# A change to a kernel

A Trainium2 kernel in Tile. Each change is traced through the code before it is run; then its result is given, and at the end why.

## The inputs

From the reference program:

~~~python
D_MODEL = 1024
BATCH = 1
SEQ = 4096
DEPTH = 1
CHUNK = 64
D_MIX = D_MODEL
SB_WIDTH = D_MIX // 2
SB_HEADS = 8
SB_HEAD_DIM = SB_WIDTH // SB_HEADS
SB_BLOCK = 128
HG_WIDTH = D_MIX - SB_WIDTH
HG_EXPAND = 128
HG_HEADS = HG_WIDTH // HG_EXPAND
PLE_DIM = 256
N_GROUPS = 4
EXPERTS_PER_GROUP = 8
N_EXPERTS = N_GROUPS * EXPERTS_PER_GROUP
TOP_K = 2
D_EXPERT = D_MODEL // 2
EPS = 1e-6
IN_COLS = 3 * SB_WIDTH + 4 * HG_WIDTH
kernel_name = "hymba_sb_hgrn2_hmoe_ple"
_drawn_inputs = setup_inputs
def setup_inputs(seed: int = 0) -> dict:
    key = jax.random.key(seed)
    ks = jax.random.split(key, 20)
    f32 = jnp.float32
    def nrm(k, shape, scale):
        return jax.random.normal(k, shape, f32) * scale
    def gain(k, shape):
        return 1.0 + 0.01 * jax.random.normal(k, shape, f32)
    return {
        "x": nrm(ks[0], (BATCH, SEQ, D_MODEL), 1.0),
        "p": nrm(ks[1], (DEPTH, BATCH, SEQ, PLE_DIM), 1.0),
        "attn_norm_w": gain(ks[2], (DEPTH, D_MODEL)),
        "w_in": nrm(ks[3], (DEPTH, D_MODEL, IN_COLS), D_MODEL ** -0.5),
        "sb_norm_w": gain(ks[4], (DEPTH, SB_WIDTH)),
        "hg_lower_bounds": nrm(ks[5], (DEPTH + 1, HG_WIDTH), 0.5),
        "hg_norm_w": gain(ks[6], (DEPTH, HG_WIDTH)),
        "w_out": nrm(ks[7], (DEPTH, D_MIX, D_MODEL), D_MIX ** -0.5),
        "ffn_norm_w": gain(ks[8], (DEPTH, D_MODEL)),
        "w_group_router": nrm(ks[9], (DEPTH, D_MODEL, N_GROUPS), D_MODEL ** -0.5),
        "b_group_router": nrm(ks[10], (DEPTH, N_GROUPS), 0.01),
        "w_expert_router": nrm(ks[11], (DEPTH, D_MODEL, N_EXPERTS), D_MODEL ** -0.5),
        "b_expert_router": nrm(ks[12], (DEPTH, N_EXPERTS), 0.01),
        "w_exp_gate": nrm(ks[13], (DEPTH, N_EXPERTS, D_MODEL, D_EXPERT), D_MODEL ** -0.5),
        "w_exp_up": nrm(ks[14], (DEPTH, N_EXPERTS, D_MODEL, D_EXPERT), D_MODEL ** -0.5),
        "w_exp_down": nrm(ks[15], (DEPTH, N_EXPERTS, D_EXPERT, D_MODEL), D_EXPERT ** -0.5),
        "ple_norm_w": gain(ks[16], (DEPTH, D_MODEL)),
        "w_ple_proj": nrm(ks[17], (DEPTH, PLE_DIM, D_MODEL), PLE_DIM ** -0.5),
        "w_ple_gate": nrm(ks[18], (DEPTH, D_MODEL, D_MODEL), D_MODEL ** -0.5),
        "final_norm_w": gain(ks[19], (D_MODEL,)),
    }
def setup_inputs(seed=0):
    import zlib
    import numpy as np
    out = dict(_drawn_inputs(seed))
    spreads = {}
    factors = {'attn_norm_w': 3.569,
     'sb_norm_w': 14.101,
     'hg_norm_w': 6.247,
     'ffn_norm_w': 3.826,
     'b_group_router': 5.013,
     'b_expert_router': 13.23,
     'ple_norm_w': 64.0,
     'final_norm_w': 32.209}
    for name, (base, spread) in spreads.items():
        noise = np.random.default_rng([zlib.crc32(name.encode()), seed]).standard_normal(out[name].shape)
        drawn = base * np.exp(spread * noise) if base else spread * noise
        out[name] = __import__('jax').numpy.asarray(drawn.astype(out[name].dtype))
    for name, factor in factors.items():
        out[name] = (out[name] * factor).astype(out[name].dtype)
    return out
~~~

## The kernel

This version passes the check below. Parts that the changes do not touch are left out, as marked.

~~~python
from contextlib import ExitStack
import concourse.bass as bass
import concourse.tile as tile
from concourse import mybir
from concourse.masks import make_identity
F32 = mybir.dt.float32
F32R = mybir.dt.float32r
BF = mybir.dt.bfloat16
I32 = mybir.dt.int32
U8 = mybir.dt.uint8
AF = mybir.ActivationFunctionType
OP = mybir.AluOpType
# ... lines 13 to 16 left out
T = 4096
# ... lines 18 to 64 left out
BPC = CH // P
# ... lines 66 to 125 left out
def mix_phase(tc, nc, x, xt, anw, w_in, lbd, mix, qd, kd, vd, atd, C, flag, wp, atp, next_weights, filler):
    with tc.tile_pool(name="gw", bufs=1) as gw, tc.tile_pool(name="r4", bufs=3) as r4p, \
            tc.tile_pool(name="l6", bufs=2) as l6, tc.tile_pool(name="l4", bufs=2) as l4, \
            tc.tile_pool(name="v2", bufs=6) as v2, tc.tile_pool(name="tm", bufs=2) as tm, \
            tc.tile_pool(name="sm", bufs=1) as sm, \
            tc.tile_pool(name="pj", bufs=2, space=PSUM) as pj, tc.tile_pool(name="ptp", bufs=2, space=PSUM) as ptp, \
            tc.tile_pool(name="pz", bufs=2, space=PSUM) as pz, tc.tile_pool(name="po", bufs=2, space=PSUM) as po:
# ... lines 133 to 142 left out
        def prep(c):
# ... lines 144 to 161 left out
            def spread_r():
                ps = ptp.tile([P, CH], F32, name="xrb", tag="tp", padded_shape=[P, 512])
                for b in range(BPC):
                    s = slice(b * P, (b + 1) * P)
# ... lines 166 to 231 left out
        before = gw.tile([P, 2, P], BF, name="amask")
# ... lines 233 to 244 left out
        for j in range(2):
            other = slice((1 - j) * HD, (2 - j) * HD)
            nc.vector.tensor_scalar(QL[j][other].rearrange("p a (b t) -> p (a b) t", t=P), C["id"][other].rearrange("p (o t) -> p o t", o=1)
                                    .broadcast_to([HD, 8, P]), 0.0, None, op0=OP.mult)
# ... lines 249 to 252 left out
        def level_mask(B, j=None):
# ... lines 254 to 287 left out
        def tok_major(at, wkey, b, part):
# ... lines 289 to 291 left out
            s = slice(b * P, (b + 1) * P)
# ... lines 293 to 295 left out
        def col_major(at, wkey, j, part):
# ... lines 297 to 299 left out
            s = slice(j * P, (j + 1) * P)
# ... lines 301 to 304 left out
        def proj_a(c):
# ... lines 306 to 318 left out
                        nc.vector.tensor_scalar(t[:, pr:pr + 2, 0:P], C["id"].rearrange("p (o t) -> p o t", o=1)
                                                .broadcast_to([P, 2, P]), 0.0, None, op0=OP.mult)
            def qk(key, pr, part):
# ... lines 322 to 330 left out
                for j in range(2):
                    own, other = slice(j * HD, (j + 1) * HD), slice((1 - j) * HD, (2 - j) * HD)
# ... lines 333 to 346 left out
        def attn(c):
            S = {}
            def zz(h):
# ... lines 350 to 352 left out
                for b in range(BPC):
                    q = slice(b * P, (b + 1) * P)
# ... lines 355 to 377 left out
                    nc.tensor.transpose(pt[:, j, :], S[h][:, j * P:(j + 1) * P], C["id"])
# ... lines 379 to 428 left out
        def proj_b(hp, c):
# ... lines 430 to 440 left out
            def begin():
# ... lines 442 to 448 left out
                Q[key].update(f=t[:, 0], q=t[:, 1], S=s.rearrange("p h (c t) -> p (h c) t", t=P), kh=u[:, 0], qg=u[:, 1])
            def qf(j, h, part):
                if j == 1 and h == 0 and part == 0:
                    begin()
                o = col_major(at, f"qf{hp}", 2 * j + h, part)
                if part == 1:
                    q = Q[key]
                    hh = 2 * hp + h
                    sg = tm.tile([P, 512], F32, name="sp", tag="sp")[:, 0:CH]
                    nc.scalar.activation(sg, o, AF.Sigmoid)
                    if j == 1:
                        f = q["f"][:, h, :]
                        nc.scalar.activation(f, sg, AF.Identity, scale=oml[:, hh:hh + 1], bias=lb[:, hh:hh + 1])
                        nc.scalar.activation(q["kh"][:, h, :], f, AF.Copy, scale=-1.0, bias=1.0)
                    else:
                        nc.vector.tensor_tensor(q["q"][:, h, :], o, sg, op=OP.mult)
                        nc.vector.tensor_tensor(q["qg"][:, h, :], q["q"][:, h, :], q["f"][:, h, :], op=OP.mult)
            st = [lambda j=j, h=h, part=part: qf(j, h, part) for j in (1, 0) for h in range(2) for part in range(2)]
            return st + [lambda b=b, part=part: ig(b, part) for b in range(BPC) for part in range(4)]
        def rec(hp, c):
            key = (hp, c)
            q = Q[key]
            S = {}
            G = 2 * BPC
            def gs(t):
                return t.rearrange("p h (c t) -> p (h c) t", t=P)
            def parts(li):
                t = tm.tile([P, 512], F32, name="on", tag="on")
                n = 512
                if li < 0:
                    nc.vector.tensor_tensor(t, q["kh"].rearrange("p h t -> p (h t)"), q["q"].rearrange("p h t -> p (h t)"), op=OP.mult)
                elif li == 0:
                    n = 256
                    k, v = (w.rearrange("p h (n two) -> p (h n) two", two=2) for w in (q["kh"], q["qg"]))
                    nc.vector.tensor_tensor(t[:, 0:n], k[:, :, 0], v[:, :, 1], op=OP.mult)
                else:
                    k, v = (w.rearrange("p h (n two b) -> p (h n) two b", two=2, b=2) for w in (q["kh"], q["qg"]))
                    for j in range(2):
                        nc.vector.tensor_tensor(t.rearrange("p (j n b) -> p j n b", j=2, b=2)[:, j], v[:, :, 1, :],
                                                k[:, :, 0, j:j + 1].broadcast_to([P, 128, 2]), op=OP.mult)
                S["p", li] = t[:, 0:n]
            def split(li):
                t = S["p", li]
                n = t.shape[1]
                h, l = (tm.tile([P, 512], F32R, name=m, tag=m, bufs=TB.get(m)) for m in (("sn", "sp"), ("aTs", "a"))[li > 0])
                nc.scalar.activation(h[:, 0:n], t, AF.Copy)
                nc.vector.tensor_tensor(l[:, 0:n], t, h[:, 0:n].bitcast(F32), op=OP.subtract)
                S["p", li] = h[:, 0:n], l[:, 0:n]
            def narrow(li):
                h, l = S["p", li]
                n = h.shape[1]
                d = pz.tile([P, 512], F32, name="dg", tag="z")[:, 0:n]
                nc.tensor.matmul(d, Q["ones"], h, start=True, stop=False)
                nc.tensor.matmul(d, Q["ones"], l, start=False, stop=True)
                if li < 0:
                    nc.vector.tensor_tensor(q["S"], d.rearrange("p (g t) -> p g t", t=P),
                                            C["id"].rearrange("p (o t) -> p o t", o=1).broadcast_to([P, G, P]), op=OP.mult)
                    return
                B = LEV[li]
                sv = q["S"].rearrange("p g (n two b) -> p g n two b", two=2, b=B)[:, :, :, 1, :]
                for j in range(li + 1):
                    nc.vector.copy_predicated(sv, masks[li + j], d[:, j * 256:(j + 1) * 256].rearrange("p (g n b) -> p g n b", g=G, b=B))
            def grow(li):
                B = LEV[li]
                N2 = 2 * CH // (2 * B)
                tv = q["f"].rearrange("p h (n two b) -> p (h n) two b", two=2, b=B)[:, :, :, 0]
                qf = q["qg"].rearrange("p h (n two b) -> p (h n) two b", two=2, b=B)
                kf = q["kh"].rearrange("p h (n two b) -> p (h n) two b", two=2, b=B)
                nc.vector.tensor_tensor(qf[:, :, 1, :], qf[:, :, 1, :], tv[:, :, 0:1].broadcast_to([P, N2, B]), op=OP.mult)
                eng = nc.gpsimd if li > 1 else nc.vector
                eng.tensor_tensor(kf[:, :, 0, :], kf[:, :, 0, :], tv[:, :, 1:2].broadcast_to([P, N2, B]), op=OP.mult)
                if li < 6:
                    nc.vector.tensor_tensor(tv[:, :, 0], tv[:, :, 0], tv[:, :, 1], op=OP.mult)
                else:
                    S["T"] = sm.tile([P, N2], F32, name="hT", tag="hT")
                    nc.vector.tensor_tensor(S["T"], tv[:, :, 0], tv[:, :, 1], op=OP.mult)
            def lev(li):
                B = LEV[li]
                n = 64 // B
                d = pz.tile([P, 2 * G, n, B], F32, name="lev", tag="z")[:, 0:G]
# ... lines 529 to 538 stand in the diff
                    for i, s in own:
                        nc.tensor.matmul(d[s, g, i, :], gs(q["kh"])[:, g, s], qv[:, g, i, 1, :], start=True, stop=True)
                grow(li)
                for i, s in own:
                    nc.vector.tensor_copy(sv[s, :, i, :], d[s, :, i, :])
            def khT():
                pt = ptp.tile([P, G, P], F32, name="khT", tag="tp")
                for g in range(G):
                    nc.tensor.transpose(pt[:, g, :], gs(q["kh"])[:, g, :], C["id"])
                S["kt"] = tm.tile([P, G, P], F32, name="a", tag="a", bufs=TB["a"])
                nc.scalar.activation(S["kt"], pt, AF.Copy)
            def out(j):
                if j == 0:
                    S["o"] = po.tile([P, BPC, 2, P], F32, name="o", tag="o")
                o = S["o"]
                u = pz.tile([P, 4, P], F32, name="u", tag="z")
                for h in range(2):
                    v = Q[key, "v", j][:, h * P:(h + 1) * P]
                    g = h * BPC + j
                    nc.tensor.matmul(o[:, j, h, :], q["S"][:, g, :], v, start=True, stop=False)
                    nc.tensor.matmul(u[:, h, :], S["kt"][:, g, :], v, start=True, stop=True)
                    nc.tensor.matmul(o[:, j, h, :], gs(q["qg"])[:, g, :], Q["state"][:, 2 * hp + h, :], start=False, stop=True)
                for h in range(2):
                    g = h * BPC + j
                    nc.vector.scalar_tensor_tensor(Q["state"][:, 2 * hp + h, :], Q["state"][:, 2 * hp + h, :], S["T"][:, g:g + 1],
                                                   u[:, h, :], op0=OP.mult, op1=OP.add)
            def norm1():
                sq = tm.tile([P, 512], F32, name="on", tag="on")
                nc.scalar.activation(sq, S["o"].rearrange("p a b c -> p (a b c)"), AF.Square)
                ms = sm.tile([P, 4], F32, name="hms", tag="hms")
                nc.vector.tensor_reduce(ms, sq.rearrange("p (a d) -> p a d", a=4), axis=AX.X, op=OP.add)
                S["r"] = sm.tile([P, 4], F32, name="hrs", tag="hrs")
                rsqrt_newton(nc, sm, S["r"], ms, 1.0 / P, EPS, "hnr", nc.gpsimd)
            def norm2():
                on = tm.tile([P, BPC, 2, P], F32, name="on", tag="on")
                nc.vector.tensor_tensor(on.rearrange("p a b c -> p (a b) c"), S["o"].rearrange("p a b c -> p (a b) c"),
                                        S["r"].rearrange("p (h o) -> p h o", o=1).broadcast_to([P, 4, P]), op=OP.mult)
                for j in range(BPC):
                    onf = on[:, j].rearrange("p b c -> p (b c)")
                    nc.vector.tensor_tensor(onf, onf, Q[key, "v", j][:, 256:512], op=OP.mult)
                    r0 = c * CH + j * P
                    nc.sync.dma_start(mix[r0:r0 + P, 512 + hp * 256:512 + (hp + 1) * 256], onf)
            st = [lambda li=li: lev(li) for li in range(2, 7)] + [khT] + [lambda j=j: out(j) for j in range(BPC)] + [norm1] + [norm2]
            early = [lambda: parts(-1), lambda: parts(0), lambda: (split(-1), split(0)), lambda: grow(0), lambda: parts(1),
                     lambda: split(1), lambda: narrow(-1), lambda: narrow(0), lambda: grow(1), lambda: narrow(1)]
            if (hp, c) == (0, 0):
                early = [early[i] for i in (0, 1, 2, 3, 6, 7, 4, 5, 8, 9)]
                at = FIRST
            else:
                at = EARLY
            at = list(zip(at, early)) + list(zip(LATE, st))
            return turns(at, 3)
        pmx = sm.tile([P, 1], F32, name="pmx")
        def flag_max():
            nc.vector.tensor_reduce(pmx, pcar.rearrange("p b c -> p (b c)"), axis=AX.X, op=OP.max)
        def final_flag():
            pt = ptp.tile([P, P], F32, name="pmt", tag="tp")
            nc.tensor.transpose(pt[0:1, :], pmx, C["id"])
            nc.vector.tensor_reduce(pmx[0:1, :], pt[0:1, :], axis=AX.X, op=OP.max)
            nc.vector.tensor_scalar(flag, pmx[0:1, :], 0.0, None, op0=OP.is_gt)
        jobs = [("A", 0, c) for c in range(NCH)] + [("B", hp, c) for hp in range(2) for c in range(NCH)]
        def spread(st, lo, hi):
            return [(lo + (hi - lo) * (i + 0.5) / len(st), f) for i, f in enumerate(st)]
        last = NCH - 1
        late, behind = [], [[]]
        for i, (kind, hp, c) in enumerate(jobs):
            sides = [behind.pop(0)]
            main = proj_a(c) if kind == "A" else proj_b(hp, c)
            now, *after = ([], *attn(c)) if kind == "A" else rec(hp, c)
            sides.append(now)
            behind = [sum(v, []) for v in zip_longest(behind, after, fillvalue=[])]
            if not i:
                sides.append(spread(wq, 0.02, 0.35))
            if i + 1 < len(jobs):
                nk, _, n_c = jobs[i + 1]
                if nk == "A":
                    sides.append(prep(n_c))
                    if n_c + 1 < NCH:
                        sides.append([(XLOAD, lambda n_c=n_c: xload(n_c + 1))])
                else:
# ... lines 619 to 667 left out
def phase_a_general(tc, nc, mix, qd, kd, vd, C, R, first):
    flag = nc.values_load(R["aflag"][0:1, 0:1], min_val=0, max_val=1)
    with tc.If(flag > 0):
        with tc.For_i(0, T // P, 1) as iv, tc.tile_pool(name="gw", bufs=1) as gw, tc.tile_pool(name="gs", bufs=2) as gs, \
                tc.tile_pool(name="gp", bufs=2, space=PSUM) as gp:
# ... lines 673 to 683 left out
            def block(r0, diag):
                n = "d" if diag else "j"
                k = gs.tile([HD, NH, P], F32, name="gk" + n, tag="gk" + n)
                nc.sync.dma_start(k, kd.rearrange("(h d) t -> d h t", d=HD)[:, :, bass.ds(r0, P)])
                v = gs.tile([P, NH * HD], F32, name="gv" + n, tag="gv" + n)
                nc.sync.dma_start(v, vd[bass.ds(r0, P), :])
                for h in range(NH):
# ... lines 691 to 694 left out
                    sn = gs.tile([P, P], F32, name="gsn" + n, tag="gsn" + n)
                    sp = gs.tile([P, P], F32, name="gsp" + n, tag="gsp" + n)
                    nc.scalar.activation(sn, z, AF.Sigmoid, scale=-0.125)
                    nc.scalar.activation(sp, z, AF.Sigmoid, scale=0.125)
                    pt = gs.tile([P, P + 1], F32, name="gpt" + n, tag="gpt" + n)
# ... lines 700 to 704 left out
                    nc.tensor.transpose(aT, sp, C["id"])
# ... lines 706 to 732 left out
CB = CC // P
# ... lines 734 to 762 left out
def phase_c(tc, nc, x, mix, fnw, wgr, bgr, wer, ber, h1d, mnd, idtab, C, R, W, mT, first, wp, atp, filler):
    with tc.tile_pool(name="cw", bufs=1) as cw, tc.tile_pool(name="cst", bufs=2) as cst, \
            tc.tile_pool(name="cx", bufs=4, reuse_waits="tile") as cx, \
            tc.tile_pool(name="ch", bufs=3) as chp, tc.tile_pool(name="cs", bufs=2) as cs, \
            tc.tile_pool(name="pj", bufs=3, space=PSUM) as pj, tc.tile_pool(name="ptp", bufs=3, space=PSUM) as ptp, \
            tc.tile_pool(name="pr", bufs=2, space=PSUM) as pr:
# ... lines 769 to 796 left out
                        nc.tensor.transpose(ps[:, j, b * P:(b + 1) * P], ms_[c][b][:, k * P:(k + 1) * P], C["id"])
# ... lines 798 to 815 left out
        nc.vector.tensor_tensor(fold, C["id"][0:72, 0:36], C["id"][0:72, 36:72], op=OP.add)
# ... lines 817 to 826 left out
        def proj(c):
            ps = {}
            def pp(b, n, part):
# ... lines 830 to 834 left out
                for k in range(part * 4, part * 4 + 4):
                    s = slice(b * P, (b + 1) * P)
# ... lines 837 to 848 left out
        def post(c):
# ... lines 850 to 935 left out
            def route3():
# ... lines 937 to 941 left out
                gs = small("gs", CB, 1)
                V.tensor_reduce(gs[:, :, 0], ge, axis=AX.X, op=OP.add)
                den = small("den", CB, 1)
                V.scalar_tensor_tensor(den, d, 1.0, gs, op0=OP.add, op1=OP.mult)
                V.reciprocal(den, den)
                G = R["gate"][:, c * CB:(c + 1) * CB, :]
                V.tensor_copy(G[:, :, 0:1], den)
                V.tensor_tensor(G[:, :, 1:2], d, den, op=OP.mult)
# ... lines 950 to 1026 left out
class Embed:
    def __init__(self, nc, p_in, wpp, ed, ident):
        self.nc, self.p, self.w, self.ed, self.id = nc, p_in, wpp, ed, ident
# ... lines 1030 to 1058 left out
    def steps(self, chunks, ready=None):
# ... lines 1060 to 1076 left out
        def mm(c, b, n):
            t, w = S["t", c], self.wt
            ps = self.new["pe"]()
            s = slice(b * P, (b + 1) * P)
            q = slice(n * 512, (n + 1) * 512)
# ... lines 1082 to 1177 left out
def expert_tables(nc, pool, ptp, C, R):
# ... lines 1179 to 1196 left out
    def half(q):
        n = NE // 2
        es = slice(q * n, (q + 1) * n)
# ... lines 1200 to 1223 left out
        inc, B = S["inc"][0:MAXOV, :], MAXOV
# ... lines 1225 to 1238 left out
        tb, B = S["tb"], MAXOV
        ps = ptp.tile([P, 512], F32, name="otp", tag="tp")
        for j in range(2):
            nc.tensor.transpose(ps[0:1, j * B:(j + 1) * B], tb[:, j:j + 1], C["id"][0:B, 0:B])
        V.tensor_copy(R["ovt"][:, 0:2 * B], ps[0:1, 0:2 * B])
        V.tensor_copy(R["ovt"][:, 2 * B:2 * B + 1], S["inc"][0:1, NE - 1:NE])
    return [rows, lambda: half(0), lambda: half(1), over, over2, over3]
# ... lines 1246 to 1263 left out
def phase_d(tc, nc, wg, wu, wd, fnw, wpp, p, wpg, pnw, mnd, idtab, yd, C, R, em, fs, early, last_chunks, drp, dsp, dx):
    with tc.tile_pool(name="dw", bufs=1) as dw, tc.tile_pool(name="dt", bufs=2) as dt, \
            tc.tile_pool(name="pd", bufs=2, space=PSUM, reuse_waits="tile") as pd, \
            tc.tile_pool(name="ptp", bufs=2, space=PSUM, reuse_waits="tile") as ptp, ExitStack() as es:
# ... lines 1268 to 1338 left out
        def gate_a(t, key):
            o = [dsp.tile([P, 2048], F32R, name="wp" + n, tag="wp" + n) for n in "hl"]
            for j in range(2):
                q = slice(j * D, (j + 1) * D)
# ... lines 1343 to 1345 left out
        def gate_b(t, key, h, l):
            for j in range(2):
                q = slice(j * D, (j + 1) * D)
# ... lines 1349 to 1366 left out
                nc.tensor.transpose(ps[:, s * P:(s + 1) * P], t[:, k * P:(k + 1) * P], C["id"])
# ... lines 1368 to 1410 left out
        def tail(e, n):
# ... lines 1412 to 1414 left out
            at = [slice(32 * k, 32 * k + 32) for k in range(FB)]
# ... lines 1416 to 1424 left out
        def down(e, n, s):
# ... lines 1426 to 1440 left out
            else:
                b, r0 = min(P, m - s * P), BASE[e] + s * P
                for k in range(FB):
                    c = slice(s * P, s * P + b)
# ... lines 1445 to 1453 left out
        with tc.tile_pool(name="fl", bufs=1) as fl:
# ... lines 1455 to 1504 left out
def phase_d_over(tc, nc, wg, wu, wd, fnw, mnd, idtab, yd, C, R):
    nov = nc.values_load(R["ovt"][0:1, 2 * MAXOV:2 * MAXOV + 1], min_val=0, max_val=MAXOV)
    with tc.If(nov > 0):
        with tc.For_i(0, nov, 1) as iv, tc.tile_pool(name="ow", bufs=1) as ow, tc.tile_pool(name="os", bufs=2) as osp, \
                tc.tile_pool(name="op", bufs=1, space=PSUM) as op:
# ... lines 1510 to 1521 left out
                nc.tensor.transpose(ps, x[:, k * P:(k + 1) * P], C["id"])
# ... lines 1523 to 1548 left out
def phase_e(tc, nc, h1d, yd, ed, fnlw, out, C, R, W, drp, dx, filler):
    NB_ = T // P
    with tc.tile_pool(name="ew", bufs=1) as ew, tc.tile_pool(name="et", bufs=3) as et, \
            tc.tile_pool(name="es", bufs=2) as es, tc.tile_pool(name="ehp", bufs=6) as ehp, \
            tc.tile_pool(name="eyp", bufs=6) as eyp, \
            tc.tile_pool(name="pj", bufs=5, space=PSUM) as pj, \
            tc.tile_pool(name="ptp", bufs=3, space=PSUM) as ptp:
# ... lines 1556 to 1571 left out
        def comb(i):
            G = R["gate"][:, i, :]
            for j in range(2):
                nc.vector.scalar_tensor_tensor(H[i], Y[i][j], G[:, j:j + 1], H[i], op0=OP.mult, op1=OP.add)
# ... lines 1576 to 1592 left out
                nc.tensor.transpose(ps[:, j, :], Y[i][1][:, k * P:(k + 1) * P], C["id"])
# ... lines 1594 to 1607 left out
        def proj(i):
            ps = {}
            def pp(n, part):
                th, tl = TT[i]
                q = slice(n * 512, (n + 1) * 512)
                if part == 0:
                    ps["g"] = pj.tile([P, 512], F32, name="pj", tag="pj")
                for k in (2 * part, 2 * part + 1):
                    wh, wl = W.out["e", part]
                    s = slice(k % 2 * D + n * 512, k % 2 * D + n * 512 + 512)
# ... lines 1618 to 1625 left out
        def half(n):
            i = NB_ - 1
            q = slice(n * 512, (n + 1) * 512)
# ... lines 1629 to 1654 left out
        for i in range(NB_):
            st = []
            A, B, Z = i + 2 < NB_, i + 1 < NB_, i > 0
# ... lines 1658 to 1676 left out
            if i == NB_ - 1:
                otile(i)
                st.append((EAT[12], lambda: half(0)))
            weave(proj(i), st)
        half(1)
# ... lines 1682 to 1688 left out
def trunk(tc, x, xt, p, attn_norm_w, w_in, sb_norm_w, hg_lower_bounds, hg_norm_w, w_out, ffn_norm_w, w_group_router,
# ... lines 1690 to 1692 left out
    with tc.tile_pool(name="dram", bufs=1, space=DRAM) as dp, tc.tile_pool(name="c", bufs=1) as cp, tc.manual_schedule():
# ... lines 1694 to 1708 left out
        with ExitStack() as early_e, ExitStack() as early:
# ... lines 1710 to 1712 left out
            with tc.tile_pool(name="AT", **right) as at1, tc.tile_pool(name="W", bufs=5, side="right") as w5:
# ... lines 1714 to 1757 left out
~~~

## The check

Each version is built for the chip and then run in the instruction-level simulator with its race detector on. The run must end, and the outputs must be finite and agree with the reference within bounds. A version can fail by a data race, a semaphore race, a deadlock, NaN or inf, wrong values, a read of memory that it has not written, or a refusal by the build. The simulator fills memory that was never written with NaN and refuses most reads of bytes that still belong to an earlier tile. Tile gives a tile its slot at its first write; tiles of one tag take their slots in the order in which the code first writes them, while other ready work may be reordered; a deadlock over slots is found when the kernel is built.

## Change 1, to the kernel above

~~~diff
--- before.py
+++ after.py
@@ -529,10 +529,22 @@
                 qv = q["qg"].rearrange("p h (c n two b) -> p (h c) n two b", two=2, b=B, n=n)
                 sv = q["S"].rearrange("p g (n two b) -> p g n two b", two=2, b=B)[:, :, :, 1, :]
                 if li < 5:
+                    m = n // 2
                     for g in range(G):
-                        nc.tensor.matmul(d[:, g, :, :], gs(q["kh"])[:, g, :], qv[:, g, :, 1, :], start=True, stop=True)
+                        for j in range(2):
+                            s, w = slice(64 * j, 64 * j + 64), slice(m * j, m * j + m)
+                            nc.tensor.matmul(d[s, g, w, :], gs(q["kh"])[:, g, s], qv[:, g, w, 1, :], start=True, stop=True)
                     grow(li)
                     nc.vector.copy_predicated(sv, masks[li + 1], d)
+                    return
+                if li == 6:
+                    s = slice(0, B)
+                    half = [slice(B * j, B * j + B) for j in range(2)]
+                    for g in range(G):
+                        nc.tensor.matmul(d[half[g % 2], g, 0, :], gs(q["kh"])[:, g, s], qv[:, g, 0, 1, :], start=True, stop=True)
+                    grow(li)
+                    for j in range(2):
+                        nc.vector.tensor_copy(sv[s, j::2, 0, :], d[half[j], j::2, 0, :])
                     return
                 own = [(i, slice(2 * B * i, 2 * B * i + B)) for i in range(n)]
                 for g in range(G):
~~~

### Trace

1. The diff has two parts, both in `lev(li)`.
- Part a (`li < 5`): the full matmul per `g` becomes two matmuls on `d[s, g, w, :]`, with `s` a 64-partition half and `w` a half of the `n` axis. It touches PSUM tile `lev` (pool `pz`, tag `z`), `q["kh"]` and `qv`. `grow(li)` and `copy_predicated(sv, masks[li + 1], d)` are unchanged.
- Part b (`li == 6`): a new branch. Matmuls go to `d[half[g % 2], g, 0, :]`, then `grow(li)`, then two `tensor_copy` from `d[half[j], j::2, 0, :]` into `sv[s, j::2, 0, :]`. Level 5 keeps the `own` code.

2. Constants. `LEV` and `CH` are left out, so they are inferred from printed lines. `norm1` views `[P, BPC, 2, P]` with `a=4` in 512 columns, so BPC = 2, CH = 256, G = 4. `parts` uses b=2 for level 1, and `grow(6)` must give N2 = 512/(2B) = 4 for `S["T"][:, g:g + 1]`. Hence B = 64 at level 6 and LEV[li] = 2^li. `lev` runs for li = 2..6:
- li=2: B=4, n=16, m=8.
- li=3: B=8, n=8, m=4.
- li=4: B=16, n=4, m=2.
- li=5: B=32, n=2.
- li=6: B=64, n=1.

3. Shape of `d`. The tile is `[P, 8, n, B]` fp32, which is 8 × 64 × 4 = 2048 bytes, one bank. `[:, 0:G]` takes columns 0..255, and group g owns columns 64g..64g+63. No allocation changes.

4. Part a, writes by hand, li=2, g=0.
- j=0: output partitions 0..63, w = 0:8, columns 0..31. lhsT is `gs(kh)[:, 0, 0:64]`, K=128, M=64. rhs is `qv[:, 0, 0:8, 1, :]`, 32 elements.
- j=1: partitions 64..127, w = 8:16, columns 32..63.
- g=2, li=3: columns 128..159 on partitions 0..63, and 160..191 on 64..127.
- g=3, li=4: columns 192..223 on partitions 0..63, and 224..255 on 64..127.

Each half writes m·B = 32 columns at every level. The output start partitions 0 and 64 agree with the column-tile positions of the Trainium skill, "TensorE: Matmul & The Clock Gate". The operands are in SBUF and the output is in PSUM, which is legal.

5. Are the needed values still produced? Block i pairs keys at tokens 2Bi..2Bi+B−1 with queries in the second half of the block, as `own = [(i, slice(2 * B * i, 2 * B * i + B)) ...]` shows. For i < m the keys lie below 2Bm = 64, and for i ≥ m they lie in 64..127. For li=4, i=1 has keys 32..47 (j=0) and i=2 has keys 64..79 (j=1). Every diagonal block is covered with the same numbers as before.

6. Do the several `start=True` matmuls in one bank disturb each other? Each has `start=True, stop=True` and nothing accumulates. The Trainium skill, "PSUM — Partial Sum Buffer", states that a first matmul clears status bits and leaves data, and that bytes it does not write keep their old contents. It also says column tiles may share a bank, whereas row tiles may not. All of these matmuls have K=128 from partition 0, so they are one row tile. Written blocks survive, and unwritten bytes stay as the slot's previous user left them.

7. What does the reader take? `nc.vector.copy_predicated(sv, masks[li + 1], d)` names the whole `d`: 128 partitions × 256 columns. After the change, this tile's writers cover only half of that. For each g, the unwritten blocks are:
- partitions 0..63 × columns 64g+32..64g+63;
- partitions 64..127 × columns 64g..64g+31.

The old line `d[:, g, :, :]` wrote all of them. Who writes them now under the name `lev` before this read? No line does: `d` is created in this call, there is no memset, and `grow(li)` touches only `f`, `qg` and `kh`.

8. What lies in those bytes? Tag `z` has 2 slots. For (hp, c) = (0, 0), `narrow(-1)`, `narrow(0)` and `narrow(1)` allocate `dg` tiles of tag `z` and write 512, 256 and 512 columns on all 128 partitions (`Q["ones"]` as lhsT, with all 128 partitions of `d` named). Three tiles over two slots write at least columns 0..255 of both slots. The exact interleaving comes from `FIRST`, `LATE` and `turns`, which are left out. `lev(2)` follows `grow(1)` by its data, so the early steps are under way before it. Whichever slot `lev(2)` takes, the off-diagonal blocks belong to an earlier tile or were never written.

9. Does the mask close this? `level_mask` is left out. By step 5 only diagonal blocks are wanted, so the mask should be zero off the diagonal, and the stale values would then not reach `q["S"]`. The mask selects what is stored. It does not shrink the source access pattern, which still spans the unwritten blocks. The check refuses most reads of bytes that still belong to an earlier tile. The Trainium skill does not say that a predicated copy skips its source where the predicate is zero. The old level-5 code is consistent with this: where only `own` blocks are written, it reads only `d[s, :, i, :]`. The suspicion leads to a refused read in the first `lev(2)`.

10. Ordering of that read. The slot is handed over after the earlier tile's release, and Tile makes `copy_predicated` wait for the eight matmuls into `d`. No two accesses are unordered, so the fault is stale ownership and not a race.

11. Part b, writes. s = 0:64, half = [0:64, 64:128].
- g=0: partitions 0..63, columns 0..63.
- g=1: partitions 64..127, columns 64..127.
- g=2: partitions 0..63, columns 128..191.
- g=3: partitions 64..127, columns 192..255.

lhsT `gs(kh)[:, g, 0:64]` has M=64, matching the 64 output partitions. The values equal those of the old `own` entry (0, 0:64).

12. Part b, reads. j=0 reads `d[0:64, 0::2, 0, :]`, which is g = 0 and 2. j=1 reads `d[64:128, 1::2, 0, :]`, which is g = 1 and 3. Both match step 11 exactly, so only written bytes are read. Shapes are [64, 2, 64] on both sides, and together the two copies fill g = 0..3 of `sv[0:64]`.

13. The j=1 copy moves PSUM partitions 64..127 to SBUF partitions 0..63. It has one input, so the hang for two SBUF inputs in different quadrants does not apply. Both starts are multiples of 32, and each operand carries its own start address. Whether the builder accepts this shift cannot be seen from the printed lines. A refusal remains a minor possibility.

14. `grow(6)` rewrites `qg` and `kh` after the matmuls read them, in the same order as before, and Tile tracks that write-after-read.

15. Weighing. The values on the used blocks are unchanged (steps 5, 11), accumulation is safe (step 6), and there is no race (step 10). A build refusal of the shifted copy would come first but is only possible. The full-tile read of `d` in `copy_predicated` meets half-unwritten bytes on every schedule, first at li=2 of job ("B", 0, 0). The forecast is a refused read of stale PSUM data. A pass would need the simulator to ignore masked source elements.

Verdict before the run: it reads memory that it has not written, or goes out of bounds (chance of passing: 17 in 100).

### Result

The version read memory that it had not written, or went out of bounds.

~~~text
RuntimeError: Attempt to read data for psum tensor lev_10227 (id: 474) accessed memory that's potentially conflicting with
  - dg_10164 (line 500, 
~~~

## Trying a fix

Steps 7 to 9 of the trace already found this fault. The tensor `lev_10227` is the tile `lev`, and `dg_10164` is an earlier `narrow` tile of tag `z`, whose bytes the full read of `d` still meets. The message is cut after line 500, which belongs to `dg_10164`.

~~~diff
--- before.py
+++ after.py
@@ -536,5 +536,7 @@
                             nc.tensor.matmul(d[s, g, w, :], gs(q["kh"])[:, g, s], qv[:, g, w, 1, :], start=True, stop=True)
                     grow(li)
-                    nc.vector.copy_predicated(sv, masks[li + 1], d)
+                    for j in range(2):
+                        s, w = slice(64 * j, 64 * j + 64), slice(m * j, m * j + m)
+                        nc.vector.copy_predicated(sv[s, :, w, :], masks[li + 1][s, :, w, :], d[s, :, w, :])
                     return
                 if li == 6:
~~~

Each predicated copy now reads exactly the partitions and blocks that the matmuls of the same `j` wrote, at levels 2, 3 and 4, and the two halves hold every wanted diagonal block. No space is added. The main risk is `masks[li + 1]`, whose shape is left out: it is likely `[P, G, n, B]`, since `sv` and `d` have that shape. The level-6 copy from partitions 64..127 to 0..63 has perhaps not been run yet and could fail next. A pass is likely. Chance of passing: 84 in 100.

The patched version passed the check.

The run confirms that narrowing the source with the matmul output cures the fault. It also bears out the forecast's guess at the left-out `masks[li + 1]`: the four-index slice is accepted. The patch cures the fault and keeps both parts of the change; it gives up the single copy for two. The `li == 6` branch passed with it, but the patched version was not run on a chip.

## Why change 1 failed

The deciding rule is the check's: most reads of bytes that still belong to an earlier tile are refused. The message gives the earlier owner but not the reading instruction. The patch changes only the predicated copy and passed, so that copy is the reader, and its mask gives no exemption. Before the change, the matmul into `d[:, g, :, :]` wrote every byte that this copy reads.

On a chip, the Trainium skill, "PSUM — Partial Sum Buffer", says unwritten bytes keep their old data and stay readable. Harm would need `masks` to select an off-diagonal block; `level_mask` is left out, so likely only the checker objects (not run).

The trace in hindsight. Step 7 decided it; steps 8 and 9 carried it to the refusal. The pass with the copy's source narrowed shows the copy to be the reader and settles step 15's doubt about masked source elements. Step 13's doubt is settled for the build and the simulator: the patched version keeps the `li == 6` branch with its partition-shifted `tensor_copy`. Step 2 inferred `LEV` and `CH`, which are left out. Step 8's slot contents rested on the unprinted `FIRST`, `LATE` and `turns`, and step 9's zero mask on the unprinted `level_mask`; the pass agrees with that mask at the blocks no longer copied. Step 15's "first at li=2" stays likely, since the message names no level.

To carry over. When a matmul's output is narrowed to the blocks that a mask keeps, compare the written region with the full source pattern of each reader of that PSUM tile. A `copy_predicated` over the whole tile still counts as a read of the unwritten blocks, which belong to the slot's earlier tile.
